# A change to a kernel

A Trainium2 kernel in raw Bass. Each change is traced through the code before it is run; then its result is given, and at the end why.

## The inputs

From the reference program:

~~~python
D_MODEL = 1024
BATCH = 1
SEQ = 1024
DEPTH = 1
DEC_BATCH = 1
DEC_SEQ = 64
PAST_LEN = 256
CHUNK = 64
Q_BLOCK = 128
MIX_WIDTH = D_MODEL
N_DIFF_HEADS = 4
DIFF_HEAD_DIM = 64
DIFF_WIDTH = N_DIFF_HEADS * 2 * DIFF_HEAD_DIM
N_DSA_HEADS = 8
N_DSA_KV_HEADS = 2
DSA_HEAD_DIM = 64
DSA_WIDTH = N_DSA_HEADS * DSA_HEAD_DIM
N_IDX_HEADS = 4
IDX_HEAD_DIM = 64
DSA_TOPK = 256
N_ATTN_HEADS = N_DIFF_HEADS + N_DSA_HEADS
NUM_BUCKETS = 32
MAX_DISTANCE = 256
D_FF = -(-8 * D_MODEL // (3 * 256)) * 256
IN_SIZES = (DIFF_WIDTH, DIFF_WIDTH, DIFF_WIDTH,
            DSA_WIDTH, N_DSA_KV_HEADS * DSA_HEAD_DIM, N_DSA_KV_HEADS * DSA_HEAD_DIM,
            N_IDX_HEADS * IDX_HEAD_DIM, IDX_HEAD_DIM, N_IDX_HEADS)
IN_WIDTH = sum(IN_SIZES)
RMS_EPS = 1e-6
NEG_INF = -1e30
kernel_name = "hymba_diffattn_dsa_streaming_step"
_drawn_inputs = setup_inputs
def setup_inputs(seed: int = 0) -> dict:
    key = jax.random.key(seed)
    ks = jax.random.split(key, 32)
    nrm = lambda k, s: jax.random.normal(k, s, dtype=jnp.float32)
    D = D_MODEL
    return {
        "x_prompt": nrm(ks[0], (BATCH, SEQ, D)),
        "x_sample": nrm(ks[1], (DEC_BATCH, DEC_SEQ, D)),
        "cache_diff_k": nrm(ks[2], (DEPTH, DEC_BATCH, PAST_LEN, N_DIFF_HEADS, 2 * DIFF_HEAD_DIM)),
        "cache_diff_v": nrm(ks[3], (DEPTH, DEC_BATCH, PAST_LEN, N_DIFF_HEADS, 2 * DIFF_HEAD_DIM)),
        "cache_dsa_k": nrm(ks[4], (DEPTH, DEC_BATCH, PAST_LEN, N_DSA_KV_HEADS, DSA_HEAD_DIM)),
        "cache_dsa_v": nrm(ks[5], (DEPTH, DEC_BATCH, PAST_LEN, N_DSA_KV_HEADS, DSA_HEAD_DIM)),
        "cache_dsa_kidx": nrm(ks[6], (DEPTH, DEC_BATCH, PAST_LEN, IDX_HEAD_DIM)),
        "c_prompt": nrm(ks[7], (BATCH, D)),
        "c_sample": nrm(ks[8], (DEC_BATCH, D)),
        "w_ada": nrm(ks[9], (DEPTH, D, 6 * D)) * (0.5 * D ** -0.5),
        "b_ada": nrm(ks[10], (DEPTH, 6 * D)) * 0.01,
        "g_pre_mix": 1.0 + 0.05 * nrm(ks[11], (DEPTH, D)),
        "g_post_mix": 1.0 + 0.05 * nrm(ks[12], (DEPTH, D)),
        "g_pre_ffn": 1.0 + 0.05 * nrm(ks[13], (DEPTH, D)),
        "g_post_ffn": 1.0 + 0.05 * nrm(ks[14], (DEPTH, D)),
        "w_in": nrm(ks[15], (DEPTH, D, IN_WIDTH)) * D ** -0.5,
        "lambda_q1": 0.1 * nrm(ks[16], (DEPTH, DIFF_HEAD_DIM)),
        "lambda_k1": 0.1 * nrm(ks[17], (DEPTH, DIFF_HEAD_DIM)),
        "lambda_q2": 0.1 * nrm(ks[18], (DEPTH, DIFF_HEAD_DIM)),
        "lambda_k2": 0.1 * nrm(ks[19], (DEPTH, DIFF_HEAD_DIM)),
        "g_subln": 1.0 + 0.05 * nrm(ks[20], (DEPTH, 2 * DIFF_HEAD_DIM)),
        "w_out": nrm(ks[21], (DEPTH, MIX_WIDTH, D)) * MIX_WIDTH ** -0.5,
        "w_gate_up": nrm(ks[22], (DEPTH, D, 2 * D_FF)) * D ** -0.5,
        "w_down": nrm(ks[23], (DEPTH, D_FF, D)) * D_FF ** -0.5,
        "rel_bias_table": 0.5 * nrm(ks[24], (NUM_BUCKETS, N_ATTN_HEADS)),
    }
def setup_inputs(seed=0):
    import zlib
    import numpy as np
    out = dict(_drawn_inputs(seed))
    spreads = {}
    factors = {'b_ada': 3.025,
     'g_post_mix': 3.801,
     'g_pre_ffn': 2.864,
     'g_post_ffn': 3.899,
     'g_subln': 4.458}
    for name, (base, spread) in spreads.items():
        noise = np.random.default_rng([zlib.crc32(name.encode()), seed]).standard_normal(out[name].shape)
        drawn = base * np.exp(spread * noise) if base else spread * noise
        out[name] = __import__('jax').numpy.asarray(drawn.astype(out[name].dtype))
    for name, factor in factors.items():
        out[name] = (out[name] * factor).astype(out[name].dtype)
    return out
~~~

## The kernel

This version passes the check below. Parts that the changes do not touch are left out, as marked.

~~~python
from contextlib import ExitStack
import math
import concourse.bass as bass
import numpy as np
from concourse import mybir
ALU = mybir.AluOpType
ACT = mybir.ActivationFunctionType
F32 = mybir.dt.float32
F32R = mybir.dt.float32r
BF16 = mybir.dt.bfloat16
ARENA = 207872
D = 1024
KB = D // 128
SEQ, DEC, PAST = 1024, 64, 256
TOK = SEQ + DEC
KEYS = SEQ + PAST + DEC
NT = 9
# ... lines 18 to 24 left out
BUCKETS, MAXD = 32, 256
NREL = 1152
CHUNKS = [(0, 352), (352, 352), (704, 384)]
BLOCKS = [("iq", 0, 2304, 128), ("ik", 0, 2560, 68), ("iq", 1, 2432, 128),
# ... lines 29 to 33 left out
NB = len(BLOCKS)
# ... lines 35 to 37 left out
ADA_W = 256
N_ADA = 6 * D // ADA_W
ADA_FIRST = 2 * D // ADA_W
def rows_of(t):
    return 128 if t < 8 else DEC
# ... lines 43 to 62 left out
LATE_POINTS = 3 * 13
def dots_tiles(b):
# ... lines 65 to 78 stand in the diff
NSTEPS = 8 * NT
SLOTS = NSTEPS + 3
# ... lines 81 to 93 left out
def late_parts(slot, point):
    at = 3 * slot + point
# ... lines 96 to 116 left out
def bias_row_onehot():
    rel = 127 - np.arange(NREL)
    nb = BUCKETS // 2
# ... lines 120 to 126 left out
def build(nc, I, O):
    ctx = ExitStack()
    with ctx:
        def sb(name, shape, dt=F32):
            return ctx.enter_context(nc.sbuf_tensor(name, shape, dt))
        def ps(name, cols, dt=F32):
            return ctx.enter_context(nc.psum_tensor(name, [128, cols], dt))
        def sem(name):
            return ctx.enter_context(nc.semaphore(name))
        ident = sb("ident", [128, 128])
        identb = sb("identb", [128, 128], BF16)
        cols = sb("cols", [128, 97])
        pick = sb("pick", [128, 2])
        modT = sb("modT", [128, 48, 2])
        scaleA = sb("scaleA", [128, 2, KB, 2])
# ... lines 142 to 145 left out
        lam = sb("lam", [128, 8])
        iwn = sb("iwn", [128, NT, NH_I])
        stat = sb("stat", [128, 64])
# ... lines 149 to 161 left out
        base = [0]
        arena = ctx.enter_context(nc.sbuf_tensor("arena", [128, ARENA // 4], F32))
        A0 = arena_offset(nc, arena)
        def place(name, shape, dt, off):
            size = int(np.prod(shape[1:])) * (2 if dt == BF16 else 4)
            assert off + size <= ARENA, (name, off + size)
            t = nc.alloc_sbuf_tensor_at(name, shape, dt, offset=A0 + off)
            base[0] = off + size
            return t
        def then(name, shape, dt=F32):
            return place(name, shape, dt, (base[0] + 31) // 32 * 32)
        kTp = place("kTp", [128, NH_D, SEQ], F32, 0)
        skDp = then("skDp", [128, 2, SEQ])
        vsbp_off = base[0]
        work = place("work", [128, WORK_N], F32, 45312)
        kTd = place("kTd", [128, NH_D, KEYS - SEQ], F32, ARENA - 7680)
        skDd = then("skDd", [128, 2, KEYS - SEQ])
# ... lines 179 to 202 stand in the diff
        rrow = then("rrow", [12, NREL])
        tab = then("tab", [BUCKETS, 12])
        scrap = place("scrap", [128, WORK_N], mybir.dt.uint8, 168448)
        vsbp = place("vsbp", [128, 8, 640], F32, vsbp_off)
        eq = place("eq", [128, 1024], BF16, 63488)
        scrap2 = place("scrap2", [128, 1024], mybir.dt.uint8, 63488)
# ... lines 209 to 229 left out
        base[0] = 116736
# ... lines 231 to 254 left out
        S = [ps(f"S{m}", 1024) for m in range(2)]
        T = [ps(f"T{m}", 512) for m in range(2)]
        PJW = ps("PJ", 1024)
        PJ = [PJW[:, 0:512], PJW[:, 512:1024]]
# ... lines 259 to 261 left out
        r_dram = nc.dram_tensor("r_scratch", [12, NREL], F32, kind="Internal").ap()
# ... lines 263 to 325 left out
        x2_stored = [sem(f"x2_stored{i}") for i in range(2)]
        ld_params = sem("ld_params")
# ... lines 328 to 335 stand in the diff
        t_filled = [sem(f"t_filled{i}") for i in range(2)]
        t_freed = [sem(f"t_freed{i}") for i in range(2)]
# ... lines 338 to 344 stand in the diff
        x_squared = sem("x_squared")
# ... lines 346 to 353 stand in the diff
        chunk_out = sem("chunk_out")
        nat_stored = [sem(f"nat_stored{i}") for i in range(2)]
        q_stored = [sem(f"q_stored{i}") for i in range(2)]
        r_made = sem("r_made")
        r_out = sem("r_out")
        r_stored = sem("r_stored")
        dots_done = sem("dots_done")
        relu_done = sem("relu_done")
# ... lines 362 to 370 stand in the diff
                    eng.wait_ge(lows[i], (count + 1 - i) // 2)
        def t_wait_free(eng, key):
            g = T_INDEX[key]
            if g >= 2:
                eng.wait_ge(t_freed[g % 2], g // 2)
            return T[g % 2]
        def t_wait_full(eng, key):
            g = T_INDEX[key]
            eng.wait_ge(t_filled[g % 2], g // 2 + 1)
            return T[g % 2]
        def t_wait_freed(eng, key):
            g = T_INDEX[key]
            eng.wait_ge(t_freed[g % 2], g // 2 + 1)
        def filled(key):
            return t_filled[T_INDEX[key] % 2]
        def freed(key):
            return t_freed[T_INDEX[key] % 2]
        def low_rows(eng, highs, lows, low, rows, high, t):
            r, c = rows_of(t), 128 * t
# ... lines 390 to 395 stand in the diff
            return [(0, c0, SEQ - c0), (SEQ - c0, SEQ + PAST, c0 + n - SEQ)]
        def keys_at(prompt, decode, part, h, k, n):
            return prompt[part, h, k:k + n] if k < SEQ else decode[part, h, k - SEQ:k - SEQ + n]
        def nat_source(b, t):
            kind, h, _, w = BLOCKS[b]
# ... lines 401 to 439 left out
        block = ctx.enter_context(nc.Block())
        @block.sync
        def _(sp):
# ... lines 443 to 458 stand in the diff
                _, _, c, n = BLOCKS[b]
                sp.dma_start(wraw[:, b % 2, :, 0:n], I["w_in"].rearrange("(k p) n -> p k n", p=128)
# ... lines 461 to 481 stand in the diff
                sp.dma_start(cachek[:, i, 512:640], I["c_sk"][r].rearrange("p h e -> p (h e)")
                             ).then_inc(ld_cache, 16)
                sp.dma_start(cachek[:, i, 640:704], I["c_ik"][r]).then_inc(ld_cache, 16)
            def store_nat(b):
                prompt, sample, w = nat_outputs(b)
                for q in range(3):
                    t_wait_freed(sp, ("nat", b, q))
# ... lines 489 to 491 left out
            sp.wait_ge(r_out, 3)
            sp.dma_start(r_dram, rrow[:, :]).then_inc(r_stored, 16)
# ... lines 494 to 497 left out
            for b in range(NB):
# ... lines 499 to 507 left out
                if b in QBLOCKS:
                    sp.wait_ge(chunk_out, 3 * (b + 1))
# ... lines 510 to 519 left out
            def load_e(e):
# ... lines 521 to 524 left out
                for p0, c0, c1 in bias_pieces(t):
                    src = bass.AP(tensor=r_dram.tensor, offset=j * NREL + (0 if t < 8 else 64) + p0 + c0,
                                  ap=[[1, 64], [1, c1 - c0]])
                    sp.dma_start(ering[p0:p0 + 64, e % 4, c0:c1], src).then_inc(ld_e[e % 4], 16)
            def load_tile(t):
# ... lines 530 to 534 left out
                if t < 8:
                    v = vsbp[:, t, :]
                    rows = slice(128 * t, 128 * t + 128)
# ... lines 538 to 548 left out
            for i in range(2):
                rows = slice(128 * i, 128 * i + 128)
# ... lines 551 to 572 left out
            def load_rows(t):
# ... lines 574 to 576 left out
                src = I["x_p"][128 * t:128 * (t + 1), :] if t < 8 else I["x_s"]
# ... lines 578 to 614 left out
            for part, rows in enumerate((slice(0, 128), slice(64, 128))):
                n = rows.stop - rows.start
                sp.dma_start(gate2[rows, part, :], g_dram[16 + 8 * part:24 + 8 * part, :]
                             .rearrange("(a k) c -> a (k c)", a=1).broadcast_to([n, D])).then_inc(ld_gate2, 16)
            sp.wait_ge(y_stored, 16 * NT)
        @block.gpsimd
        def _(pool):
# ... lines 622 to 628 left out
            pool.tensor_scalar(identn[:, :], identb[:, :], -NEG, None, ALU.mult).then_inc(consts, 1)
            pool.memset(csil[:, :, :], 0.0).then_inc(csil_zero, 1)
            for i in range(3):
                if i:
                    pool.wait_ge(pick_made, i)
                pool.tensor_tensor(pick[:, :], ident[:, 0:2] if i == 0 else pick[:, :],
                                   ident[:, 32 * i + 32:32 * i + 34], ALU.add).then_inc(pick_made, 1)
# ... lines 636 to 638 left out
            def rsqrt_mean(at, n, done, p0=0):
                r = at.shape[0]
                pool.tensor_scalar(at, at, 1.0 / n, EPS, ALU.mult, ALU.add).then_inc(pchain, 1)
                pchain_n[0] += 1
                pool.wait_ge(pchain, pchain_n[0])
                pool.tensor_tensor(at, at, minus_half[p0:p0 + r, :], ALU.pow).then_inc(done, 1)
            def low_w(b):
                pool.wait_ge(w_hi, b + 1)
# ... lines 647 to 663 stand in the diff
                pool.memset(target[:, 1, i:i + 1], float(2 * k - n - 1)).then_inc(targets_set, 1)
                pool.memset(target[:, 2, i:i + 1], float(n - k + 1)).then_inc(targets_set, 1)
            pool.memset(count[:, :], 0.0).then_inc(targets_set, 1)
            for b in range(2, NB):
                low_w(b)
            pool.wait_ge(chunk_done, 3 * NB)
# ... lines 670 to 734 left out
            def add_to_output(t):
                pool.wait_ge(y_scaled, t + 1)
                pool.dma_start(y_out(t), yacc[y_rows(t), t, :], accum_op=ALU.add).then_inc(y_stored, 16)
            for i in range(2):
                pool.wait_ge(x2_stored[i], 16 * ((NT + 1 - i) // 2))
            for t in range(NT):
                rows = y_rows(t)
                at = mss[rows, 0, t:t + 1]
                pool.wait_ge(y_mean, t + 1)
                pool.tensor_tensor(at, at, minus_half[rows, :], ALU.pow).then_inc(y_rms, 1)
# ... lines 745 to 748 left out
        @block.scalar
        def _(act):
            t_wait_freed(act, ("params",))
            act.wait_ge(csil_zero, 1)
            nc.scalar.activation(csil[:, :, 0:2], cols[:, 0:16].rearrange("p (g k) -> p k g", g=2), ACT.Silu
                                 ).then_inc(silu_done, 1)
# ... lines 755 to 773 stand in the diff
                for j in range(4):
                    k = 4 + j
                    last = nc.scalar.activation(dst[:, t % 2, k, 0:r], bank[:, 128 * j:128 * j + r], ACT.Identity,
# ... lines 777 to 803 stand in the diff
                if kind == "iq":
                    last = copy(iqT[:, h, c0:c0 + n])
                elif kind == "dk":
                    for o, k, m in key_pieces(c0, n):
                        last = copy(keys_at(kTp, kTd, slice(0, 128), h, k, m), o=o, m=m)
                elif kind in ("dq", "sq"):
                    if c == 0 and q_count[b] > 0:
                        act.wait_ge(q_stored[q_slot[b]], 16 * q_count[b])
                    last = copy(qst[:, q_slot[b], c0:c0 + n], scale=SCALE)
                else:
                    if kind in ("sk", "ik"):
                        for o, k, m in key_pieces(c0, n):
                            for half in range(2):
                                dst = slice(64 * half, 64 * half + 64)
                                if kind == "sk":
                                    for g in range(2):
                                        copy(keys_at(skDp, skDd, dst, g, k, m), slice(64 * g, 64 * g + 64), o, m)
                                else:
                                    copy(ikD[dst, k:k + m], slice(0, 64), o, m)
                    if c == 0:
                        prev = [p for p in NATURAL if p < b and BLOCKS[p][0] != "dk"]
                        if prev:
                            t_wait_full(act, ("nat", prev[-1], 2))
                    last = copy(vT[0:w, c0:c0 + n], slice(0, w))
# ... lines 828 to 848 stand in the diff
                        last = nc.scalar.activation(kTd[:, 2 * j + m, 0:PAST],
                                                    bank[:, 256 * m:256 * m + 256], ACT.Copy)
                    last.then_inc(freed(("cache", j)), 1)
                else:
                    for half in range(2):
# ... lines 854 to 858 left out
                    last.then_inc(freed(("cache", j)), 1)
            def nat_out(b):
                s = nat_slot[b]
                w = BLOCKS[b][3]
                for q in range(3):
                    bank = t_wait_full(act, ("nat", b, q))
# ... lines 865 to 872 left out
                    nc.scalar.activation(nat[0:r, s, 4 * q:4 * q + nt, 0:e], view[:, :, 0:e], ACT.Copy
                                         ).then_inc(freed(("nat", b, q)), 1)
            for b in range(NB):
                pairs = [(t, p) for t in dots_tiles(b) for p in range(2)]
                for c in range(4):
                    for t, p in pairs[c:c + 1]:
                        r, n = rows_of(t), nkeys(t)
                        for hh in range(2):
                            u = NH_I * (t - 2) + 2 * p + hh
                            act.wait_ge(dots_done, u + 1)
                            if u >= 2:
# ... lines 884 to 894 stand in the diff
            act.wait_ge(lam_ready, 1)
            nc.scalar.activation(lam[:, 2:4], lam[:, 0:2], ACT.Exp).then_inc(lam_ready, 1)
            act_copy = lambda out, in_, **kw: nc.scalar.activation(out, in_, ACT.Copy, **kw)
            def prob_out(s, m, q):
                t, _, r, _ = step(s)
                key = ("p", s, m, q)
                blocks = key_blocks(t)[4 * q:4 * q + 4]
                bank = t_wait_full(act, key)
# ... lines 903 to 910 left out
                last.then_inc(freed(key), 1)
            def pair_out(s):
                t, i, r, _ = step(s)
                act.wait_ge(pv_done, s + 1)
                act_copy(oT[t][:, i, 0:r], PJ[0][:, 0:r]).then_inc(o_read, 1)
            def head_out(s):
                t, i, r, _ = step(s)
                bank = t_wait_full(act, ("o", s))
                act_copy(oT[t][:, i, 0:r], bank[:, 0:r], scale=subln[:, 0:1]).then_inc(freed(("o", s)), 1)
# ... lines 920 to 930 left out
            def square_m(t):
# ... lines 932 to 935 left out
                nc.scalar.activation(msb[0:r, t % 2, :], OUT[t % 2][0:r, :], ACT.Square,
                                     accum_out=mss[0:r, 0, t:t + 1]).then_inc(m_squared, 1)
            def square_x2(t):
                r = rows_of(t)
                act.wait_ge(x2_ready, t + 1)
                nc.scalar.activation(xt[0:r, t % 2, :], msb[0:r, t % 2, :], ACT.Square,
                                     accum_out=mss[0:r, 1, t:t + 1]).then_inc(x2_squared, 1)
# ... lines 943 to 957 left out
            for slot in range(SLOTS):
# ... lines 959 to 968 left out
                if slot < NSTEPS:
                    _, _, r, n = step(slot)
                    for m in range(2):
                        act.wait_ge(biased, 2 * slot + m + 1)
                        p = sc[0:r, slot % 3, m, 0:n]
                        nc.scalar.activation(p, p, ACT.Exp, scale=-1.0, bias=nmax[0:r, slot % 4, m:m + 1],
                                             accum_out=rsum[0:r, slot % 4, m:m + 1]).then_inc(exp_done, 1)
# ... lines 976 to 1006 left out
            def ffn_act(g, more):
# ... lines 1008 to 1011 left out
                def high_hidden(u):
                    slot, c = divmod(u, 3)
                    c0, n = CHUNKS[c]
                    act.wait_ge(hv_ready, PAIRS + 6 * g + u + 1)
                    act_copy(ah[:, slot, c0:c0 + n], hv[:, u % 2, 0:n]).then_inc(a_hi, 1)
                for u in range(6):
# ... lines 1018 to 1021 left out
                    nc.scalar.activation(sg[:, u % 2, 0:n], S[u % 2][:, 0:n], ACT.Silu).then_inc(silu_out, 1)
# ... lines 1023 to 1030 left out
            for t in range(NT):
                rows = y_rows(t)
# ... lines 1033 to 1038 left out
        def _(dve):
            chain = [0]
            def link(ins):
                chain[0] += 1
                ins.then_inc(vchain, 1)
# ... lines 1044 to 1089 stand in the diff
            def counted(j, i, least_score):
                t = TOPK_TILES[i]
                r, n, o = rows_of(t), nkeys(t), WORK0[t]
                out = scrap[0:r, o:o + n] if j < PROJ_STEPS else scrap2[0:r, 0:n]
                ins = nc.vector.tensor_scalar(out, work[0:r, o:o + n], least_score, None, ALU.is_ge, ALU.add,
                                              accum_out=rows_at(count, i))
# ... lines 1096 to 1231 left out
            for slot in range(SLOTS):
# ... lines 1233 to 1238 left out
                for m in range(2):
                    if slot < NSTEPS:
# ... lines 1241 to 1251 left out
                        nc.vector.tensor_tensor_reduce(out=sc[0:r, s % 3, m, 0:n], in0=S[m][0:r, 0:n], in1=rev,
                                                       scale=-1.0, scalar=3.0e38, op0=ALU.add, op1=ALU.min,
                                                       accum_out=nmax[0:r, s % 4, m:m + 1]).then_inc(biased, 1)
# ... lines 1255 to 1327 left out
            def mean(t):
                at = mss[y_rows(t), 0, t:t + 1]
                dve.wait_ge(y_squared, t + 1)
                nc.vector.tensor_scalar(at, at, 1.0 / D, EPS, ALU.mult, ALU.add).then_inc(y_mean, 1)
            def finish(t):
                rows, g = y_rows(t), int(t == 8)
# ... lines 1334 to 1336 left out
                nc.vector.scalar_tensor_tensor(out=yacc[rows, t, :], in0=yacc[rows, t, :],
                                               scalar=mss[rows, 0, t:t + 1], in1=gate2[rows, g, :],
                                               op0=ALU.mult, op1=ALU.mult).then_inc(y_scaled, 1)
            def ffn_dve(g, last):
# ... lines 1341 to 1347 left out
                for u in range(18):
                    t, half = divmod(u, 2)
                    dve.wait_ge(y_done, 18 * g + u + 1)
                    at = yacc[:, t, 512 * half:512 * half + 512]
                    nc.vector.tensor_tensor(at, at, YB[u % 3][:, :], ALU.add).then_inc(y_added, 1)
# ... lines 1353 to 1362 left out
        @block.tensor
        def _(pe):
            pe.wait_ge(consts, 2)
# ... lines 1366 to 1385 stand in the diff
                r = rows_of(t)
                pe.wait_ge(xn_ready, t + 1)
                for half in range(2):
# ... lines 1389 to 1428 stand in the diff
                if u:
                    pe.wait_ge(relu_done, u)
                for o in range(0, n, 512):
                    m = min(512, n - o)
                    for hh in range(2):
                        part = slice(64 * hh, 64 * hh + 64)
                        last = pe.matmul(S[hh][0:r, o:o + m], iqT[part, p, 128 * t:128 * t + r],
# ... lines 1436 to 1443 stand in the diff
                    if j < 2:
                        h = 2 * j + m // 2
# ... lines 1446 to 1452 left out
            for b in range(NB):
                kind, _, _, w = BLOCKS[b]
                if b == 3:
                    pe.wait_ge(chunk_out, 9)
                pairs = [(t, p) for t in dots_tiles(b) for p in range(2)]
# ... lines 1458 to 1467 stand in the diff
                    pe.wait_ge(chunk_out, 3 * (v + 1))
                    for q in range(3):
# ... lines 1470 to 1472 left out
                            last = pe.transpose(bank[0:rows_of(t), o:o + wv], nat_source(v, t), ident[0:wv, 0:wv])
                        last.then_inc(filled(("nat", v, q)), 1)
# ... lines 1475 to 1483 stand in the diff
                         ).then_inc(filled(("gates",)), 1)
            def transpose_probs(key):
                _, s, m, q = key
# ... lines 1487 to 1491 left out
                bank = t_wait_free(pe, key)
                for j, (o, w) in enumerate(key_blocks(t)[4 * q:4 * q + 4]):
                    last = pe.transpose(bank[0:w, 128 * j:128 * j + r], sc[0:r, s % 3, m, o:o + w], ident[0:r, 0:r])
                last.then_inc(filled(key), 1)
            def scores(s):
# ... lines 1497 to 1508 left out
                for o, w in spans:
                    for m in range(2):
                        part = slice(64 * m, 64 * m + 64)
# ... lines 1512 to 1682 left out
def kernel(**inputs):
# ... lines 1684 to 1686 left out
    arrays, I, O = {}, {}, {}
    for name, arg, shape in INPUTS:
        arrays["in_" + name] = np.ascontiguousarray(inputs[arg]).reshape(shape)
        I[name] = nc.dram_tensor("in_" + name, shape, F32, kind="ExternalInput").ap()
    arrays["in_onehot"] = bias_row_onehot()
    I["onehot"] = nc.dram_tensor("in_onehot", (BUCKETS, NREL), F32, kind="ExternalInput").ap()
    for name, shape, _ in OUTPUTS:
        O[name] = nc.dram_tensor("out_" + name, shape, F32, kind="ExternalOutput").ap()
# ... lines 1695 to 1697 left out
~~~

## The check

Each version is built for the chip and then run in the instruction-level simulator with its race detector on. The run must end, and the outputs must be finite and agree with the reference within bounds. A version can fail by a data race, a semaphore race, a deadlock, NaN or inf, wrong values, a read of memory that it has not written, or a refusal by the build. The simulator fills memory that was never written with NaN and refuses most reads of bytes that still belong to an earlier tile. The race detector takes semaphore waits and drains, with what follows from them, as order. Queue order serves between TensorE's matmuls and transposes, except in the row-tile case below; on another engine it does not order a compute instruction's write after an earlier compute instruction's read, whatever the distance. It also counts as data races, when nothing orders them, two engines on one PSUM bank and 32-partition quadrant, reads included; two matmuls from different row tiles of one tiling mode into one bank and quadrant; and two Pool instructions in which different Q7 cores both read or both write the same 16 partitions, the cores being counted from each operand's start partition. A wait on an engine's compute instruction covers its earlier compute instructions. Most reads of SBUF or PSUM bytes last written under another tensor's name are refused, padding included.

## Change 1, to the kernel above

~~~diff
--- before.py
+++ after.py
@@ -65,14 +65,12 @@
     return [t for t in TOPK_TILES if b == 3 + (t - 2) // 2]
 def ada_after(b):
     return [ADA_FIRST + 2 * (b - 8), ADA_FIRST + 2 * (b - 8) + 1] if 8 <= b < 16 else []
-def ada_slot(j):
-    return j % 4 if j < ADA_FIRST else j % 2
+ADA_PAIRS = [(j, ADA_FIRST // 2 + j) for j in range(ADA_FIRST // 2)]
+FIRST_CHUNKS = [(0, 0), (0, 1), (0, 2), (1, 0), (1, 1)]
 def ada_turn(j):
-    same = [i for i in range(j) if ada_slot(i) == ada_slot(j)]
-    return len(same) + 1, (same[-1] if same else None)
+    return (j - ADA_FIRST) // 2 + 1, j - 2 if j >= ADA_FIRST + 2 else None
 LAST = NT - 1
 SPLIT_SLOT = 67
-EARLY = {5: 0, 8: 1}
 FGROUPS = FF // 256
 YBANKS = 3
 PAIRS = 2
@@ -179,24 +177,26 @@
         ada = place("ada", [128, 2, KB, ADA_W], F32, vsbp_off)
         vT = then("vT", [128, TOK])
         adarow = place("adarow", [128, ADA_W], F32, 63488)
-        csil = then("csil", [128, KB, 32])
+        xT = place("xT", [128, KB, TOK], F32, 0)
+        xsq = place("xsq", [128, D], F32, 40960)
+        csil = place("csil", [128, KB, 32], F32, 64512)
         hTh = place("hTh", [128, KB, TOK], F32R, 65536)
         hTl = then("hTl", [128, KB, TOK], F32R)
         wraw = then("wraw", [128, 2, KB, 128])
         wh = then("wh", [128, 2, KB, 128], F32R)
         wl = then("wl", [128, 2, KB, 128], F32R)
-        ada_more = place("ada_more", [128, 2, KB, ADA_W], F32, base[0] - 2 * 8 * KB * 128)
+        ada_first = [place(f"ada_first{j}", [128, KB, ADA_W], F32, (65536 if j < 4 else 100352) + 8 * TOK * (j % 4))
+                     for j in range(ADA_FIRST)]
+        base[0] = 159744
+        xin = place("xin", [128, NT, D], F32, 159744)
+        base[0] = 159744
         iqT = then("iqT", [128, 2, TOK])
         ikD = then("ikD", [128, KEYS])
-        late = base[0]
         qst = then("qst", [128, 2, TOK])
         relu = then("relu", [128, 2, 1024])
         nat = then("nat", [128, 2, NT, 128])
         assert base[0] <= ARENA - 7680
         prow = place("prow", [97, 128], F32, base[0] - 512)
-        vt = place("vt", [128, 2, KB, 128], F32, base[0] - 2 * NT * 128 * 4)
-        xin = place("xin", [128, 2, D], F32, late)
-        xn = then("xn", [128, 2, D])
         work_off = 45312
         cachek = place("cachek", [128, 2, 704], F32, work_off)
         onehot = then("onehot", [BUCKETS, NREL])
@@ -328,8 +328,9 @@
         ld_lam = sem("ld_lam")
         ld_tab = sem("ld_tab")
         ld_cache = sem("ld_cache")
-        ld_ada = [sem(f"ld_ada{i}") for i in range(4)]
-        ld_x = [sem(f"ld_x{i}") for i in range(2)]
+        ld_ada = [sem(f"ld_ada{j}") for j in range(ADA_FIRST)]
+        ld_more = [sem(f"ld_more{i}") for i in range(2)]
+        ld_x = [sem(f"ld_x{t}") for t in range(NT)]
         ld_w = [sem(f"ld_w{i}") for i in range(2)]
         consts = sem("consts")
         vchain = sem("vchain")
@@ -338,7 +339,7 @@
         silu_done = sem("silu_done")
         csil_zero = sem("csil_zero")
         pick_made = sem("pick_made")
-        mod_ready = sem("mod_ready")
+        x_modulated = sem("x_modulated")
         ada_used = sem("ada_used")
         ada_out = sem("ada_out")
         ada_cols = sem("ada_cols")
@@ -346,8 +347,8 @@
         xn_ready = sem("xn_ready")
         rms_ready = sem("rms_ready")
         pchain = sem("pchain")
-        hi_ready = sem("hi_ready")
-        lo_ready = [sem(f"lo_ready{i}") for i in range(2)]
+        x_hi = sem("x_hi")
+        x_lo = [sem(f"x_lo{i}") for i in range(2)]
         w_hi = sem("w_hi")
         w_lo = sem("w_lo")
         chunk_done = sem("chunk_done")
@@ -362,9 +363,12 @@
         score_acc = sem("score_acc")
         gates_ready = sem("gates_ready")
         g_stored = sem("g_stored")
-        def ada_in(j):
-            slot = ada_slot(j)
-            return ada[:, slot, :, :] if slot < 2 else ada_more[:, slot - 2, :, :]
+        def low_x(eng, k):
+            eng.wait_ge(x_hi, k + 1)
+            eng.tensor_tensor(hTl[:, k, :], xT[:, k, :], hTh[:, k, :].bitcast(F32), ALU.subtract
+                              ).then_inc(x_lo[k % 2], 1)
+        def chunk_bank(i):
+            return [PJ[0], PJ[1], S[0][:, 512:1024], S[1][:, 0:512], S[1][:, 512:1024]][i] if i < 5 else PJ[i % 2]
         def wait_lows(eng, lows, count):
             for i in range(2):
                 if (count + 1 - i) // 2:
@@ -390,6 +394,8 @@
             eng.wait_ge(highs, t + 1)
             eng.tensor_tensor(low[:, :, c:c + r], rows[:, t % 2, :, 0:r], high[:, :, c:c + r].bitcast(F32),
                               ALU.subtract).then_inc(lows[t % 2], 1)
+        def r_bank(i):
+            return (S[1][0:12, 0:384], S[1][0:12, 512:896], S[0][0:12, 512:896])[i]
         def key_pieces(c0, n):
             if c0 + n <= SEQ:
                 return [(0, c0, n)]
@@ -443,16 +449,17 @@
             for i, (name, r0, n) in enumerate(PARAM_ROWS):
                 sp.dma_start(prow[r0:r0 + n, :], I[name].rearrange("(r c) -> r c", c=128)).then_inc(ld_params, 16)
             def load_ada(j):
-                slot, last = ada_slot(j), ada_turn(j)[1]
-                if last is not None:
-                    sp.wait_ge(ada_used, last + 1)
-                sp.dma_start(ada_in(j), I["w_ada"].rearrange("(k p) n -> p k n", p=128)
-                             [:, :, ADA_W * j:ADA_W * (j + 1)]).then_inc(ld_ada[slot], 16)
+                if j < ADA_FIRST:
+                    to, ready = ada_first[j][:, :, :], ld_ada[j]
+                else:
+                    to, ready = ada[:, j % 2, :, :], ld_more[j % 2]
+                    if ada_turn(j)[1]:
+                        sp.wait_ge(ada_used, ada_turn(j)[1] + 1)
+                sp.dma_start(to, I["w_ada"].rearrange("(k p) n -> p k n", p=128)
+                             [:, :, ADA_W * j:ADA_W * (j + 1)]).then_inc(ready, 16)
             def load_x(t):
-                if t >= 2:
-                    sp.wait_ge(xn_ready, t - 1)
                 src = I["x_p"][128 * t:128 * (t + 1), :] if t < 8 else I["x_s"]
-                sp.dma_start(xin[0:rows_of(t), t % 2, :], src).then_inc(ld_x[t % 2], 16)
+                sp.dma_start(xin[0:rows_of(t), t, :], src).then_inc(ld_x[t], 16)
             def load_w(b):
                 if b >= 2:
                     sp.wait_ge(w_lo, b - 1)
@@ -461,21 +468,18 @@
                              [:, :, c:c + n]).then_inc(ld_w[b % 2], 16)
             load_x(0)
             load_x(1)
-            for j in range(4):
-                load_ada(j)
+            sp.dma_start(tab[:, :], I["tab"]).then_inc(ld_tab, 16)
+            sp.dma_start(onehot[:, :], I["onehot"]).then_inc(ld_tab, 16)
+            for t in range(2, NT):
+                load_x(t)
+            load_w(0)
+            load_w(1)
+            for pair in ADA_PAIRS:
+                for j in pair:
+                    load_ada(j)
             for i, name in enumerate(("lq1", "lk1", "lq2", "lk2")):
                 sp.dma_start(lamv[:, i, :], I[name].rearrange("(a n) -> a n", a=1).broadcast_to([128, DH])
                              ).then_inc(ld_lam, 16)
-            sp.dma_start(tab[:, :], I["tab"]).then_inc(ld_tab, 16)
-            sp.dma_start(onehot[:, :], I["onehot"]).then_inc(ld_tab, 16)
-            for j in range(4, ADA_FIRST):
-                load_ada(j)
-            for t in range(2, 4):
-                load_x(t)
-            load_w(0)
-            load_w(1)
-            for t in range(4, NT):
-                load_x(t)
             for i in range(2):
                 r = slice(128 * i, 128 * i + 128)
                 sp.dma_start(cachek[:, i, 0:512], I["c_dk"][r].rearrange("p h e -> p (h e)")).then_inc(ld_cache, 16)
@@ -647,17 +651,13 @@
                 n = BLOCKS[b][3]
                 pool.tensor_tensor(wl[:, b % 2, :, 0:n], wraw[:, b % 2, :, 0:n],
                                    wh[:, b % 2, :, 0:n].bitcast(F32), ALU.subtract).then_inc(w_lo, 1)
-            for t in range(3):
+            for t in range(NT):
                 pool.wait_ge(x_squared, t + 1)
                 rsqrt_mean(stat[0:rows_of(t), t:t + 1], D, rms_ready)
-            for t in range(NT):
-                if t + 3 < NT:
-                    pool.wait_ge(x_squared, t + 4)
-                    rsqrt_mean(stat[0:rows_of(t + 3), t + 3:t + 4], D, rms_ready)
-                if t % 2 == 0:
-                    low_rows(pool, hi_ready, lo_ready, hTl, vt, hTh, t)
-                if t < 2:
-                    low_w(t)
+            for b in range(2):
+                low_w(b)
+            for k in range(1, KB, 2):
+                low_x(pool, k)
             for i, t in enumerate(TOPK_TILES):
                 n, k = nkeys(t), kept(t)
                 pool.memset(target[:, 0, i:i + 1], float(k)).then_inc(targets_set, 1)
@@ -755,19 +755,23 @@
             nc.scalar.activation(subln[:, :], cols[:, 96:97], ACT.Copy, scale=1.0 - LAM_INIT).then_inc(silu_done, 1)
             def split_w(b):
                 act.wait_ge(ld_w[b % 2], 16 * (b // 2 + 1))
-                if b == 0:
-                    act.wait_ge(ada_used, ADA_FIRST)
                 if b >= 2:
                     act.wait_ge(chunk_done, 3 * (b - 1))
                 n = BLOCKS[b][3]
                 nc.scalar.activation(wh[:, b % 2, :, 0:n], wraw[:, b % 2, :, 0:n], ACT.Copy).then_inc(w_hi, 1)
             def square(t):
                 r = rows_of(t)
-                act.wait_ge(ld_x[t % 2], 16 * (t // 2 + 1))
+                act.wait_ge(ld_x[t], 16)
                 if t:
                     act.wait_ge(x_squared, t)
-                nc.scalar.activation(S[1][0:r, :], xin[0:r, t % 2, :], ACT.Square, accum_out=stat[0:r, t:t + 1]
+                nc.scalar.activation(xsq[0:r, :], xin[0:r, t, :], ACT.Square, accum_out=stat[0:r, t:t + 1]
                                      ).then_inc(x_squared, 1)
+            def turned_half(t):
+                key, r = ("x", t, 1), rows_of(t)
+                bank = t_wait_full(act, key)
+                nc.scalar.activation(xT[:, 4:8, 128 * t:128 * t + r],
+                                     bank[:, :].rearrange("p (j r) -> p j r", r=128)[:, :, 0:r], ACT.Copy
+                                     ).then_inc(freed(key), 1)
             def modulate_half(key, dst, norm, t):
                 g, r = int(t == 8), rows_of(t)
                 bank = t_wait_full(act, key)
@@ -777,27 +781,20 @@
                                                 scale=scaleA[:, norm, k, g:g + 1],
                                                 bias=modT[:, 24 * norm + k, g:g + 1])
                 last.then_inc(freed(key), 1)
-            def high_part(t):
-                r, c = rows_of(t), 128 * t
-                if t == 0:
-                    act.wait_ge(mod_ready, 1)
-                if t >= 2:
-                    act.wait_ge(lo_ready[t % 2], t // 2)
-                modulate_half(("x", t, 1), vt, 0, t)
-                for half in range(2):
-                    t_wait_freed(act, ("x", t, half))
-                nc.scalar.activation(hTh[:, :, c:c + r], vt[:, t % 2, :, 0:r], ACT.Copy).then_inc(hi_ready, 1)
-            def row_out(j):
-                act.wait_ge(ada_used, j + 1)
-                if j:
-                    act.wait_ge(ada_cols, j)
-                nc.scalar.activation(adarow[:, :], S[0][:, 512 * (j % 2):512 * (j % 2) + ADA_W], ACT.Copy
-                                     ).then_inc(ada_out, 1)
+            def high_x(k):
+                act.wait_ge(x_modulated, k + 1)
+                nc.scalar.activation(hTh[:, k, :], xT[:, k, :], ACT.Copy).then_inc(x_hi, 1)
+            def row_out(i):
+                act.wait_ge(ada_used, i + 1)
+                if i:
+                    act.wait_ge(ada_cols, i)
+                at = 512 * (i % 2) if i >= ADA_FIRST else 0
+                nc.scalar.activation(adarow[:, :], S[0][:, at:at + ADA_W], ACT.Copy).then_inc(ada_out, 1)
             def chunk_evac(b, c):
                 kind, h, _, w = BLOCKS[b]
                 c0, n = CHUNKS[c]
                 i = 3 * b + c
-                bank = PJ[i % 2]
+                bank = chunk_bank(i)
                 act.wait_ge(chunk_done, i + 1)
                 copy = lambda out, part=slice(0, 128), o=0, m=n, **kw: nc.scalar.activation(
                     out, bank[part, o:o + m], ACT.Copy, **kw)
@@ -828,21 +825,26 @@
                 last.then_inc(chunk_out, 1)
             square(0)
             square(1)
-            for j in range(ADA_FIRST):
-                row_out(j)
             for i in range(3):
                 act.wait_ge(r_made, i + 1)
-                nc.scalar.activation(rrow[:, 384 * i:384 * i + 384], PJ[0][0:12, 0:384], ACT.Copy
-                                     ).then_inc(r_out, 1)
+                nc.scalar.activation(rrow[:, 384 * i:384 * i + 384], r_bank(i), ACT.Copy).then_inc(r_out, 1)
+            square(2)
+            for t in range(NT):
+                if t + 3 < NT:
+                    square(t + 3)
+                turned_half(t)
             split_w(0)
             split_w(1)
-            for t in range(NT):
-                if t + 2 < NT:
-                    square(t + 2)
-                high_part(t)
-                if t in EARLY:
-                    chunk_evac(0, EARLY[t])
-            for j in range(3):
+            for i in range(len(ADA_PAIRS)):
+                row_out(2 * i)
+                row_out(2 * i + 1)
+                high_x(2 * i)
+                high_x(2 * i + 1)
+            for b, c in FIRST_CHUNKS:
+                chunk_evac(b, c)
+                if (b, c) == (0, 2):
+                    split_w(2)
+            def cache_out(j):
                 bank = t_wait_full(act, ("cache", j))
                 if j < 2:
                     for m in range(2):
@@ -884,11 +886,13 @@
                                 act.wait_ge(score_acc, u - 1)
                             nc.scalar.activation(relu[0:r, u % 2, 0:n], S[u % 2][0:r, 0:n], ACT.Relu, scale=SCALE
                                                  ).then_inc(relu_done, 1)
-                    if c < 3 and (b or c not in EARLY.values()):
+                    if c < 3 and (b, c) not in FIRST_CHUNKS:
                         chunk_evac(b, c)
+                    if c < 3 and b == 2:
+                        cache_out(c)
                 if b - 1 in NATURAL:
                     nat_out(b - 1)
-                if b + 2 < NB:
+                if b and b + 2 < NB:
                     split_w(b + 2)
                 for j in ada_after(b):
                     row_out(j)
@@ -1044,46 +1048,50 @@
                 dve.wait_ge(vchain, chain[0])
             bank = t_wait_full(dve, ("params",))
             nc.vector.tensor_copy(cols[:, :], bank[:, 0:97]).then_inc(freed(("params",)), 1)
+            def stats(t):
+                r = rows_of(t)
+                dve.wait_ge(rms_ready, t + 1)
+                nc.vector.tensor_scalar(xin[0:r, t, :], xin[0:r, t, :], stat[0:r, t:t + 1], None, ALU.mult
+                                        ).then_inc(xn_ready, 1)
+            def turned_half(t):
+                key, r = ("x", t, 0), rows_of(t)
+                bank = t_wait_full(dve, key)
+                nc.vector.tensor_copy(xT[:, 0:4, 128 * t:128 * t + r],
+                                      bank[:, :].rearrange("p (j r) -> p j r", r=128)[:, :, 0:r]
+                                      ).then_inc(freed(key), 1)
+            stats(0)
+            stats(1)
+            for t in range(NT):
+                if t + 2 < NT:
+                    stats(t + 2)
+                turned_half(t)
+            for half in range(2):
+                t_wait_freed(dve, ("x", NT - 1, half))
+            def modulated(i):
+                k = 2 * i
+                dve.wait_ge(ada_cols, 2 * i + 2)
+                for part in range(2):
+                    m = 8 * part + k
+                    link(nc.vector.tensor_tensor(
+                        modT[:, m:m + 2, :], S[0][:, 256 + 2 * m:256 + 2 * m + 4].rearrange("p (j g) -> p j g", g=2),
+                        cols[:, 48 + m:50 + m].rearrange("p (j a) -> p j a", a=1).broadcast_to([128, 2, 2]), ALU.add))
+                link(nc.vector.scalar_tensor_tensor(
+                    out=scaleA[:, 0, k:k + 2, :], in0=modT[:, 8 + k:10 + k, :], scalar=1.0,
+                    in1=cols[:, 16 + k:18 + k].rearrange("p (j a) -> p j a", a=1).broadcast_to([128, 2, 2]),
+                    op0=ALU.add, op1=ALU.mult))
+                for kk in (k, k + 1):
+                    for g, rows in enumerate((slice(0, SEQ), slice(SEQ, TOK))):
+                        last = nc.vector.tensor_scalar(xT[:, kk, rows], xT[:, kk, rows], scaleA[:, 0, kk, g:g + 1],
+                                                       modT[:, kk, g:g + 1], ALU.mult, ALU.add)
+                    last.then_inc(x_modulated, 1)
+                low_x(nc.vector, k)
+            for i in range(len(ADA_PAIRS)):
+                modulated(i)
             dve.wait_ge(ld_lam, 64)
             for i in range(2):
                 link(nc.vector.tensor_tensor_reduce(out=lamv[:, 2 * i, :], in0=lamv[:, 2 * i, :],
                                                     in1=lamv[:, 2 * i + 1, :], scale=1.0, scalar=0.0, op0=ALU.mult,
                                                     op1=ALU.add, accum_out=lam[:, i:i + 1]))
-            def stats(t):
-                r = rows_of(t)
-                dve.wait_ge(rms_ready, t + 1)
-                if t >= 2:
-                    t_wait_full(dve, ("x", t - 2, 1))
-                nc.vector.tensor_scalar(xn[0:r, t % 2, :], xin[0:r, t % 2, :], stat[0:r, t:t + 1], None, ALU.mult
-                                        ).then_inc(xn_ready, 1)
-            def modulate(t):
-                g, r = int(t == 8), rows_of(t)
-                if t >= 2:
-                    dve.wait_ge(lo_ready[t % 2], t // 2)
-                bank = t_wait_full(dve, ("x", t, 0))
-                for k in range(4):
-                    last = nc.vector.tensor_scalar(vt[:, t % 2, k, 0:r], bank[:, 128 * k:128 * k + r],
-                                                   scaleA[:, 0, k, g:g + 1], modT[:, k, g:g + 1],
-                                                   ALU.mult, ALU.add)
-                last.then_inc(freed(("x", t, 0)), 1)
-            dve.wait_ge(freed(("params",)), 1)
-            stats(0)
-            stats(1)
-            dve.wait_ge(ada_cols, ADA_FIRST)
-            link(nc.vector.tensor_tensor(modT[:, 0:16, :], PJ[1][:, 0:32].rearrange("p (j g) -> p j g", g=2),
-                                         cols[:, 48:64].rearrange("p (j a) -> p j a", a=1).broadcast_to([128, 16, 2]),
-                                         ALU.add))
-            link(nc.vector.scalar_tensor_tensor(
-                out=scaleA[:, 0, :, :], in0=modT[:, 8:16, :], scalar=1.0,
-                in1=cols[:, 16:24].rearrange("p (j a) -> p j a", a=1).broadcast_to([128, KB, 2]),
-                op0=ALU.add, op1=ALU.mult))
-            nc.vector.tensor_copy(lam[:, 6:7], lam[:, 0:1]).then_inc(mod_ready, 1)
-            for t in range(NT):
-                if t >= 1 and t + 1 < NT:
-                    stats(t + 1)
-                modulate(t)
-                if t and t % 2 == 0:
-                    low_rows(nc.vector, hi_ready, lo_ready, hTl, vt, hTh, t - 1)
             nc.vector.tensor_copy(lam[:, 4:5], lam[:, 0:1]).then_inc(lam_ready, 1)
             def rows_at(tile, i):
                 return tile[0:rows_of(TOPK_TILES[i]), i:i + 1]
@@ -1366,20 +1374,27 @@
             pe.wait_ge(ld_params, 16 * len(PARAM_ROWS))
             bank = t_wait_free(pe, ("params",))
             pe.transpose(bank[:, 0:97], prow[:, :], ident[0:97, 0:97]).then_inc(filled(("params",)), 1)
-            def ada_products(j):
-                pe.wait_ge(ld_ada[ada_slot(j)], 16 * ada_turn(j)[0])
-                if j >= 2:
+            def ada_products(j, i):
+                if j < ADA_FIRST:
+                    pe.wait_ge(ld_ada[j], 16)
+                    block, at = ada_first[j][:, :, :], 0
+                    if i:
+                        pe.wait_ge(ada_out, i)
+                else:
+                    pe.wait_ge(ld_more[j % 2], 16 * ada_turn(j)[0])
+                    block, at = ada[:, j % 2, :, :], 512 * (j % 2)
                     pe.wait_ge(ada_out, j - 1)
                 for k in range(KB):
                     q = 32 * (k % 4)
-                    last = pe.matmul(S[0][q:q + 32, 512 * (j % 2):512 * (j % 2) + ADA_W], csil[:, k, :],
-                                     ada_in(j)[:, k, :], start=(k < 4), stop=(k >= 4))
+                    last = pe.matmul(S[0][q:q + 32, at:at + ADA_W], csil[:, k, :], block[:, k, :],
+                                     start=(k < 4), stop=(k >= 4))
                 last.then_inc(ada_used, 1)
-            def ada_transposes(j):
-                pe.wait_ge(ada_out, j + 1)
+            def ada_transposes(j, n):
+                pe.wait_ge(ada_out, n + 1)
                 for i in range(ADA_W // 128):
                     nb = ADA_W // 128 * j + i
-                    out = PJ[1][:, 2 * nb:2 * nb + 2] if j < ADA_FIRST else S[1][:, 2 * (nb - 16):2 * (nb - 16) + 2]
+                    out = (S[0][:, 256 + 2 * nb:258 + 2 * nb] if j < ADA_FIRST
+                           else S[1][:, 2 * (nb - 16):2 * (nb - 16) + 2])
                     last = pe.matmul(out, adarow[:, 128 * i:128 * i + 128], pick[:, :], start=True, stop=True)
                 last.then_inc(ada_cols, 1)
             def transpose_x(t):
@@ -1389,40 +1404,48 @@
                     bank = t_wait_free(pe, ("x", t, half))
                     for j in range(4):
                         k = 4 * half + j
-                        last = pe.transpose(bank[:, 128 * j:128 * j + r], xn[0:r, t % 2, 128 * k:128 * k + 128],
+                        last = pe.transpose(bank[:, 128 * j:128 * j + r], xin[0:r, t, 128 * k:128 * k + 128],
                                             ident[0:r, 0:r])
                     last.then_inc(filled(("x", t, half)), 1)
+            pe.wait_ge(ld_tab, 32)
+            for i in range(3):
+                pe.matmul(r_bank(i), tab[:, :], onehot[:, 384 * i:384 * i + 384], start=True, stop=True
+                          ).then_inc(r_made, 1)
+            for t in range(NT):
+                transpose_x(t)
+            def chunk_rows(b, c, k):
+                c0, n = CHUNKS[c]
+                w = BLOCKS[b][3]
+                for p, (wp, hp) in enumerate(((wh, hTh), (wh, hTl), (wl, hTh))):
+                    last = pe.matmul(chunk_bank(3 * b + c)[0:w, 0:n], wp[:, b % 2, k, 0:w], hp[:, k, c0:c0 + n],
+                                     start=(k == 0 and p == 0), stop=(k == KB - 1 and p == 2))
+                if k == KB - 1:
+                    last.then_inc(chunk_done, 1)
+            def first_chunks(i, which):
+                for k in (2 * i, 2 * i + 1):
+                    pe.wait_ge(x_lo[k % 2], i + 1)
+                for b, c in which:
+                    for k in (2 * i, 2 * i + 1):
+                        chunk_rows(b, c, k)
+            def chunk(b, c):
+                i = 3 * b + c
+                if c == 0:
+                    pe.wait_ge(w_lo, b + 1)
+                pe.wait_ge(chunk_out, {5: 1, 6: 0}.get(i, i - 2) + 1)
+                for k in range(KB):
+                    chunk_rows(b, c, k)
             pe.wait_ge(silu_done, 1)
             pe.wait_ge(pick_made, 3)
-            for j in range(ADA_FIRST):
-                ada_products(j)
-                if j:
-                    ada_transposes(j - 1)
-            ada_transposes(ADA_FIRST - 1)
-            pe.wait_ge(ld_tab, 32)
-            for i in range(3):
-                if i:
-                    pe.wait_ge(r_out, i)
-                pe.matmul(PJ[0][0:12, 0:384], tab[:, :], onehot[:, 384 * i:384 * i + 384], start=True, stop=True
-                          ).then_inc(r_made, 1)
-            def chunk(b, c):
-                c0, n = CHUNKS[c]
-                i, w = 3 * b + c, BLOCKS[b][3]
-                if b == 0:
-                    wait_lows(pe, lo_ready, -(-(c0 + n) // 128))
-                if c == 0:
-                    pe.wait_ge(w_lo, b + 1)
-                if i >= 2:
-                    pe.wait_ge(chunk_out, i - 1)
-                for k in range(KB):
-                    for p, (wp, hp) in enumerate(((wh, hTh), (wh, hTl), (wl, hTh))):
-                        last = pe.matmul(PJ[i % 2][0:w, 0:n], wp[:, b % 2, k, 0:w], hp[:, k, c0:c0 + n],
-                                         start=(k == 0 and p == 0), stop=(k == KB - 1 and p == 2))
-                last.then_inc(chunk_done, 1)
-            for t in range(NT):
-                transpose_x(t)
-                if t in EARLY:
-                    chunk(0, EARLY[t])
+            for i, pair in enumerate(ADA_PAIRS):
+                for part, j in enumerate(pair):
+                    ada_products(j, 2 * i + part)
+                    if i:
+                        if i == 1 and part == 0:
+                            pe.wait_ge(w_lo, 2)
+                            pe.wait_ge(r_out, 3)
+                        first_chunks(i - 1, FIRST_CHUNKS[2:] if part else FIRST_CHUNKS[:2])
+                    ada_transposes(j, 2 * i + part)
+            first_chunks(len(ADA_PAIRS) - 1, FIRST_CHUNKS)
             def dots(t, p):
                 r, n, k0 = rows_of(t), nkeys(t), key0(t)
                 u = NH_I * (t - 2) + 2 * p
@@ -1436,8 +1459,9 @@
                                          ikD[part, k0 + o:k0 + o + m], start=True, stop=True)
                         if o + m == n:
                             last.then_inc(dots_done, 1)
-            pe.wait_ge(ld_cache, 96)
-            for j in range(3):
+            def turn_cache(j):
+                if j == 0:
+                    pe.wait_ge(ld_cache, 96)
                 bank = t_wait_free(pe, ("cache", j))
                 for m in range(4):
                     i = m % 2
@@ -1458,10 +1482,12 @@
                 for c in range(4):
                     for pair in pairs[c:c + 1]:
                         dots(*pair)
-                    if c < 3 and (b or c not in EARLY.values()):
+                    if c < 3 and (b, c) not in FIRST_CHUNKS:
                         chunk(b, c)
+                    if c < 3 and b == 2:
+                        turn_cache(c)
                 for j in ada_after(b - 1)[1:]:
-                    ada_transposes(j)
+                    ada_transposes(j, j)
                 if b - 1 in NATURAL:
                     v = b - 1
                     wv = BLOCKS[v][3]
@@ -1475,9 +1501,9 @@
                 for j in ada_after(b):
                     if j == ADA_FIRST:
                         pe.wait_ge(relu_done, NH_I * len(TOPK_TILES))
-                    ada_products(j)
+                    ada_products(j, j)
                 for j in ada_after(b)[:1]:
-                    ada_transposes(j)
+                    ada_transposes(j, j)
             pe.wait_ge(gates_ready, 1)
             bank = t_wait_free(pe, ("gates",))
             pe.transpose(bank[0:32, 0:128], gates[:, :, :, :].rearrange("p a g k -> p (a g k)"), ident[:, :]
~~~

### Trace

Step 1. The hunks in order.
- Tables: `ada_slot` and `EARLY` go. `ADA_PAIRS` = (0,4),(1,5),(2,6),(3,7) and `FIRST_CHUNKS` (five chunks) arrive.
- Placement: new `xT`, `xsq` and eight `ada_first`; `csil` is placed by offset; `xin` holds 9 tiles; `vt`, `xn` and `ada_more` go.
- Semaphores: `ld_ada` ×8, `ld_more` ×2, `ld_x` ×9, `x_modulated`, `x_hi`, `x_lo`.
- Helpers: `low_x`, `chunk_bank` (PJ0, PJ1, S0 upper, S1 lower, S1 upper) and `r_bank`.
- SP: loads reordered, with no wait in `load_x`.
- Pool: nine rms values, `low_w`, then `low_x` for odd k.
- Act: `square` into `xsq`, `turned_half`, `high_x`, `row_out` from S0 column 0, and cache evacuation at b == 2.
- DVE: `stats` in place, `turned_half`, `modulated(i)` reading S0 columns 256 to 287.
- PE: ada products into S0 columns 0 to 255, ada transposes into S0 columns 256 to 287, chunk work interleaved, cache transposes at b == 2.

Step 2. Space in bytes. `xT` is 8·1088·4 = 34816, at 0..34816. `ada` is 24576..40960, `vT` 40960..45312 and `xsq` 40960..45056. `adarow` is 63488..64512 and `csil` 64512..65536. `hTh` is 65536..100352, `hTl` up to 135168, and `wraw`, `wh`, `wl` up to 159744. `xin` is 159744..196608. `nat` ends at 199936, under 200192. `prow` at 199424 is clear of `xin`. Everything fits.

Step 3. Do the `ada_first` blocks survive until used? Block j < 4 starts at 65536 + 8704j, which is planes 2j and 2j+1 of `hTh`; block 4+i covers the same planes of `hTl`. `high_x(2*i)` waits `x_modulated`, whose DVE producer waited `ada_cols` ≥ 2i+2. That count comes from PE after both products of pair i. `low_x` comes later still, so neither overwrite is early.

Step 4. x path. `square(t)` waits `ld_x[t]` ≥ 16 and `x_squared` ≥ t. Pool turns the statistic into `rms_ready`. DVE scales `xin[t]` in place and PE waits `xn_ready` ≥ t+1. Squares 0, 1, 2, then t+3 for t = 0..5, cover all nine. Tile 8 fills columns 1024..1087 of `xT`, so the matrix is fully written.
T indices: params 0, x 1..18. DVE waits both last frees before modulating, which covers Act's half too.

Step 5. `iqT` reuses `xin` bytes and `kTp` reuses `xT` bytes. Act's first such write waits `chunk_done`. PE got there after `x_lo` waits that cover the Pool and DVE reads, and after its own transposes of `xin`. These are ordered. `load_ada(8)` into `ada`, over part of `xT`, has no wait of its own; its call site is in left-out lines, so nothing is concluded.

Step 6. Could the start deadlock? Act waits `r_made` 1..3. PE makes these after params and `ld_tab` ≥ 32, and SP loads `tab` and `onehot` after only two x tiles. PE's `w_lo` ≥ 2 comes from Pool after `split_w(0)` and `split_w(1)`, which Act issues before any `row_out`. Pool issues `low_w` before `low_x`. No cycle appears.

Step 7. Chunk banks. Chunks 2, 3 and 4 reuse the three r banks, and PE waits `r_out` ≥ 3 at pair 1 first. Chunk 5 (PJ1) waits `chunk_out` ≥ 2, chunk 6 (PJ0) waits ≥ 1, chunk 7 waits ≥ 6. `chunk_done` rises only at k = 7, in the order of the list. `split_w(2)` waits `chunk_done` ≥ 3, after the last read of `wh` slot 0. At b == 3, `chunk_out` ≥ 9 precedes the dots into S. Cache keys precede nat of block 1 on both PE and Act.

Step 8. S0's lower bank. S0 has 1024 fp32 columns, two banks of 512. Products write `S[0][q:q + 32, at:at + ADA_W]` with at = 0 for q = 0, 32, 64, 96. Transposes write `S[0][:, 256 + 2 * nb:258 + 2 * nb]`, nb ≤ 15, so columns 256..287 of the same bank on all four quadrants. DVE reads those columns in `modulated`.
Does a `start` in the products damage the columns? It clears bits and leaves data, and the transposes are single start-and-stop matmuls. The values would stand.

Step 9. Is DVE's read kept apart from PE's next write? PE at pair 0:
- products(0, 0), `ada_transposes(0, 0)` after `ada_out` ≥ 1, raising `ada_cols` to 1;
- products(4, 1) after `ada_out` ≥ 1, `ada_transposes(4, 1)` after `ada_out` ≥ 2, raising `ada_cols` to 2.

DVE then runs `modulated(0)`: it waits `ada_cols` ≥ 2 and reads S0 columns 256..259 (m = 0) and 272..275 (m = 8).
PE goes straight on to `ada_products(1, 2)`. Its waits are `ld_ada[1]` ≥ 16 and `ada_out` ≥ 2. The second is already met, since transposes(4, 1) needed it; the first is a DMA. It then writes S0 columns 0..255 in all four quadrants.

Step 10. Could another wait close this? `first_chunks(i - 1, ...)` waits `x_lo`, which would follow the DVE reads, but it is called after `ada_products(j, ...)`. The `w_lo` and `r_out` waits also follow that call. Act's `row_out(2)` comes after `high_x(0)` and `high_x(1)`, which wait `x_modulated`, so Act's read is ordered; PE's write is not. `ada_transposes(1, 2)` needs `ada_out` ≥ 3 and so is ordered as well. Only the products are loose.

Step 11. The same gap recurs for pairs 2 and 3: products(2, 4) against `modulated(1)`, products(3, 6) against `modulated(2)`. After pair 3 only chunk banks are written, none of them S0 lower. The Trainium skill's PSUM page states that a TensorE write and a VectorE read in one bank and 32-partition quadrant collide even on disjoint columns, so the separate column ranges give no protection. The removed code put the transposed columns in PJ[1], and DVE read them only once, after `ada_cols` ≥ ADA_FIRST.

Step 12. Weighing. Apart from `load_ada(8)` over `xT`, left open in step 5, the arena reuse, semaphore counts and chunk rotation close on printed lines. The unordered pair is PE's `ada_products(1, 2)` write and DVE's `modulated(0)` read of S0's lower bank. No printed wait makes PE follow DVE there, and both are released by nearly the same event, so overlap is also likely in time. The forecast is a PSUM bank conflict, reported as a data race, with the values otherwise plausible.

Verdict before the run: it fails with a data race (chance of passing: 7 in 100).

### Result

The version failed with a data race.

~~~text
PsumBankConflict: PSUM bank conflict (core 0): DVE READ(S0) and the earlier PE WRITE(S0) both use PSUM bank 0, partitions 0-31, and nothing orders them: the earlier instruction is PE instruction #101 and engine DVE is only synchronized with PE instructions through #96.
Prior Instruction I-5666 :  PE Matmult out=[dt.float32@S0_set:[[1024, 32], [1, 256]]] in=[dt.float32@ada_first1_66_set+1024:[[2048, 128], [1, 256]], dt.float32@csil_59_set+128:[[256, 128], [1, 32]]] start_tensor_calc=False stop_tensor_calc=True tile_size=(128, 32) tile_position=(0, 0) 
Current Instruction I-3116 : DVE TensorTensor wait:S[ada_cols]>=2 out=[dt.float32@modT_set:[[96, 128], [1, 4]]] in=[dt.float32@S0_set+256:[[1024, 128], [1, 4]], dt.float32@cols_set+48:[[97, 128], [1, 2], [0, 2]]] op=AluOpType.add  update:S[vchain]++1
~~~

## Why change 1 failed

Another version passed the same check. Against the failing version:

~~~diff
--- before.py
+++ after.py
@@ -1380,6 +1380,8 @@
                     block, at = ada_first[j][:, :, :], 0
                     if i:
                         pe.wait_ge(ada_out, i)
+                    if i and i % 2 == 0:
+                        pe.wait_ge(x_modulated, i - 1)
                 else:
                     pe.wait_ge(ld_more[j % 2], 16 * ada_turn(j)[0])
                     block, at = ada[:, j % 2, :, :], 512 * (j % 2)
~~~

The message pairs PE instruction #101 with a DVE read of `S0`. Instruction #101 has `ada_first1` at +1024 and `csil` at +128, so k = 4 of `ada_products(1, 2)`. It writes `S[0][q:q + 32, at:at + ADA_W]` with q = 0 and at = 0, columns 0 to 255. The DVE read is the first `modT` add of `modulated(0)`, columns 256 to 259 of the same 512-column bank.

DVE waits `ada_cols` >= 2, which orders it after `ada_transposes(4, 1)`, hence "only synchronized with PE instructions through #96". PE then waits only `ld_ada[1]` >= 16 and `ada_out` >= 2. The latter is already met, so nothing holds its write behind the DVE read.

The rule is stated by the check, and the Trainium skill's PSUM page agrees: two engines on one bank and 32-partition quadrant collide, disjoint columns included.

The repair waits `x_modulated` >= 1, 3 and 5 at i = 2, 4 and 6. Each value is the first `x_modulated` increment of pair 0, 1 or 2. It comes after that pair's S0 reads, which `link` has already waited for. This cures the race.

A chip would be exposed too: if the accesses overlap, that page measures `PSUM_COLLISION` and mostly wrong data for the reader. No chip run is shown.

The trace in hindsight. The forecast was right. Steps 8 to 11 decided it: one bank for products and transposed columns, with only `ada_out` and a DMA wait before `ada_products(1, 2)`. The message names exactly that pair.

Step 11 is false in "After pair 3 only chunk banks are written, none of them S0 lower". Later `ada_products(j, j)` with even j and the dots with hh = 0, o = 0 also write S0 lower. They are harmless here, because `first_chunks(3, FIRST_CHUNKS)` has already waited both `x_lo` semaphores to 4, after the last `modulated`.

Step 5 left `load_ada(8)` over `xT` open, since its call site is left out. The repaired version leaves it unchanged and passes, which settles it for the checker. Steps 9 to 11 found the gap for later pairs too, and the repair's waits at i = 4 and 6 match them.

To carry over. When a change moves small PSUM results that VectorE reads into the unused columns of a bank TensorE keeps rewriting, check that each later TensorE write waits for the VectorE read. Disjoint columns do not separate them, and a wait on ScalarE's read of the same bank says nothing about VectorE's unless ScalarE had itself waited for VectorE's read before it.
